# A change to a kernel

A Trainium2 kernel in raw Bass. Each change is traced through the code before it is run; then its result is given, and at the end why.

## The inputs

From the reference program:

~~~python
D_MODEL = 1024
BATCH = 1
SEQ = 512
DEPTH = 1
DEC_BATCH = 8
DEC_SEQ = 1
PAST_LEN = 1024
PAGE_SIZE = 128
N_META = 16
N_HEADS = 8
HEAD_DIM = 64
ATTN_WIDTH = N_HEADS * HEAD_DIM
N_IDX_HEADS = 8
IDX_DIM = 64
TOPK_MAX = 256
N_BUCKETS = 32
MAX_DISTANCE = 128
POOL_WINDOWS = (2, 4, 8, 16)
POOL_GROUPS = 4
POOL_WIDTH = D_MODEL // 2
POOL_GROUP_DIM = POOL_WIDTH // POOL_GROUPS
POOL_STATE = 15
N_EXPERTS = 32
TOP_EXPERTS = 4
D_EXPERT = D_MODEL
SWIGLU_LIMIT = 7.0
SWIGLU_ALPHA = 1.702
MOE_BLOCK = 64
Q_BLOCK = 128
EPS = 1e-6
SEG_WIDTHS = (ATTN_WIDTH, ATTN_WIDTH, ATTN_WIDTH, N_IDX_HEADS * IDX_DIM, IDX_DIM, N_IDX_HEADS, POOL_WIDTH, D_MODEL, D_MODEL)
IN_WIDTH = sum(SEG_WIDTHS)
kernel_name = 'dsa_pool_moe_hybrid_step'
_drawn_inputs = setup_inputs
def setup_inputs(seed: int = 0) -> dict:
    key = jax.random.key(seed)
    ks = jax.random.split(key, 24)
    f32 = jnp.float32
    n_pages = PAST_LEN // PAGE_SIZE
    n_used = DEC_BATCH * n_pages
    n_pool = n_used + n_used // 4
    def nrm(k, shape, scale):
        return jax.random.normal(k, shape, f32) * scale
    return {
        'x_prompt': nrm(ks[0], (BATCH, SEQ, D_MODEL), 1.0),
        'x_sample': nrm(ks[1], (DEC_BATCH, DEC_SEQ, D_MODEL), 1.0),
        'cache_k': nrm(ks[2], (DEPTH, n_pool, PAGE_SIZE, N_HEADS, HEAD_DIM), 1.0),
        'cache_v': nrm(ks[3], (DEPTH, n_pool, PAGE_SIZE, N_HEADS, HEAD_DIM), 1.0),
        'cache_kidx': nrm(ks[4], (DEPTH, n_pool, PAGE_SIZE, IDX_DIM), 1.0),
        'state_pool': nrm(ks[5], (DEPTH, DEC_BATCH, POOL_STATE, POOL_WIDTH), 1.0),
        'page_table': jax.random.permutation(ks[6], n_pool)[:n_used].reshape(DEC_BATCH, n_pages).astype(jnp.int32),
        'meta_tokens': nrm(ks[7], (N_META, D_MODEL), 1.0),
        'rel_bias': nrm(ks[8], (N_BUCKETS, N_HEADS), 0.5),
        'g_mix': 1.0 + nrm(ks[9], (DEPTH, D_MODEL), 0.05),
        'w_in': nrm(ks[10], (DEPTH, D_MODEL, IN_WIDTH), D_MODEL ** -0.5),
        'w_pool_mix': nrm(ks[11], (DEPTH, POOL_GROUPS, POOL_GROUP_DIM, POOL_GROUP_DIM), POOL_GROUP_DIM ** -0.5),
        'pool_scale': 1.0 + nrm(ks[12], (DEPTH, POOL_WIDTH), 0.05),
        'w_br_attn': nrm(ks[13], (DEPTH, ATTN_WIDTH, D_MODEL), ATTN_WIDTH ** -0.5),
        'w_br_pool': nrm(ks[14], (DEPTH, POOL_WIDTH, D_MODEL), POOL_WIDTH ** -0.5),
        'w_out': nrm(ks[15], (DEPTH, D_MODEL, D_MODEL), D_MODEL ** -0.5),
        'g_ffn': 1.0 + nrm(ks[16], (DEPTH, D_MODEL), 0.05),
        'w_router': nrm(ks[17], (DEPTH, D_MODEL, N_EXPERTS), D_MODEL ** -0.5),
        'b_router': nrm(ks[18], (DEPTH, N_EXPERTS), 0.01),
        'w_gate_up': nrm(ks[19], (DEPTH, N_EXPERTS, D_MODEL, 2 * D_EXPERT), D_MODEL ** -0.5),
        'b_gate_up': nrm(ks[20], (DEPTH, N_EXPERTS, 2 * D_EXPERT), 0.01),
        'w_down': nrm(ks[21], (DEPTH, N_EXPERTS, D_EXPERT, D_MODEL), D_EXPERT ** -0.5),
        'b_down': nrm(ks[22], (DEPTH, N_EXPERTS, D_MODEL), 0.01),
        'g_final': 1.0 + nrm(ks[23], (D_MODEL,), 0.05),
    }
def setup_inputs(seed=0):
    import zlib
    import numpy as np
    out = dict(_drawn_inputs(seed))
    spreads = {}
    factors = {'b_gate_up': 8.0, 'b_down': 8.0}
    for name, (base, spread) in spreads.items():
        noise = np.random.default_rng([zlib.crc32(name.encode()), seed]).standard_normal(out[name].shape)
        drawn = base * np.exp(spread * noise) if base else spread * noise
        out[name] = jnp.asarray(drawn.astype(out[name].dtype))
    for name, factor in factors.items():
        out[name] = (out[name] * factor).astype(out[name].dtype)
    return out
~~~

## The kernel

This version passes the check below. Parts that the changes do not touch are left out, as marked.

~~~python
from contextlib import ExitStack
import concourse.bass as bass
import numpy as np
from concourse import mybir
F32 = mybir.dt.float32
BF16 = mybir.dt.bfloat16
I32 = mybir.dt.int32
U32 = mybir.dt.uint32
ALU = mybir.AluOpType
ACT = mybir.ActivationFunctionType
AX = mybir.AxisListType
POOL = mybir.EngineType.Pool
SP = mybir.EngineType.SP
P = 128
D = 1024
KD = D // P
META, SEQ, NS = 16, 512, 8
NP_ = META + SEQ
NT = NP_ + NS
HALF = NT // 2
NTILE = 5
# ... lines 22 to 31 left out
NE, TOPE = 32, 4
CAP = 96
SLOTS = 128
GRP = 32
PASSES = -(-NT // CAP)
SELS = NE + 1
ROUNDS = 3
SEG = 512
# ... lines 40 to 53 left out
def build_step(nc, xT, xnat, consts, g_mix, w_mt, w_wi, w_v, w_mix, pool_scale, w_bra, w_brp, w_out,
# ... lines 55 to 58 left out
    with ctx:
        def sb(name, shape, dt=F32):
            return ctx.enter_context(nc.sbuf_tensor(name, shape, dt))
        def sem(name):
            return ctx.enter_context(nc.semaphore(name))
        def dram(name, shape, dt=F32):
            return nc.dram_tensor(name, shape, dt).ap()
# ... lines 66 to 72 stand in the diff
        KI = sb("region_ki", [P, NT])
        WR = sb("region_w", [P, 4 * 1024])
        cst = sb("cst", [P, C_W])
        ones = sb("ones", [P, P])
# ... lines 77 to 86 left out
        idx_i = [sb(f"idx_i{n}", [P, 1], I32) for n in range(2)]
        cnt_i = sb("cnt_i", [1, 8], I32)
        pt_sb = sb("pt_sb", [1, NS * NPAGE], I32)
        choices = sb("choices", [P, NTILE * SELS * 3])
# ... lines 91 to 97 stand in the diff
            v = region[:, at:at + n]
            names = "abcd"[:len(shape)]
            if len(shape) == 1:
                return v
            return v.rearrange(f"p ({' '.join(names)}) -> p {' '.join(names)}", **dict(zip(names[1:], shape[1:])))
        def slot(n):
            return n * RING
# ... lines 105 to 108 left out
        tokid = cst[:, C_TOK:C_TOK + NTILE]
        trash = cst[:, C_TRASH:C_TRASH + 1]
# ... lines 111 to 123 left out
        attnT = part(X1, 0, 4, NT)
        kiT = KI[:, :]
        vN = part(VN, 0, NTILE, AW)
        wring = part(WR, 0, 4, 1024)
# ... lines 128 to 135 stand in the diff
        wi_sb = part(W6, slot(2) + 3824, KD, H)
        vexp = part(W6, slot(2) + 2208, 2, AW)
        pt = [part(W6, slot(2) + 512 * n, 512) for n in range(4)]
        causal0 = part(W6, slot(2) + 2048, P)
# ... lines 140 to 158 left out
        wo = [part(W6, slot(n), KD, 512) for n in range(2)]
        def xn(t):
            return part(QK, D * t, D) if t < 4 else part(VN, 0, D)
# ... lines 162 to 169 stand in the diff
        rt_log = part(WR, 2048, NTILE, NE)
        rt_eq = part(WR, 2208, NTILE, TOPE, NE)
        rt_eg = part(WR, 2848, NTILE, TOPE, NE)
        rt_m = part(WR, 3488, NTILE, NE)
        rt_g = part(WR, 3648, NTILE, NE)
        rt_e = part(WR, 3808, NTILE, 8)
# ... lines 176 to 189 stand in the diff
        up_t = [part(XR, 2176 + 4 * SEG * n + SEG, SEG) for n in range(2)]
        sg_t = [part(XR, 2176 + 4 * SEG * n + 2 * SEG, SEG) for n in range(2)]
        act_t = [part(XR, 2176 + 4 * SEG * n + 3 * SEG, SEG) for n in range(2)]
        yf = part(W6, 0, NTILE, D)
# ... lines 194 to 209 left out
        gcol = [small(206 + n) for n in range(2)]
        spare = small(208)
        unused = [small(209 + n) for n in range(2)]
        top_v = part(WR, 3936, NTILE, 8)
        top_i = part(WR, 3976, NTILE, 8).bitcast(U32)
        PS = ctx.enter_context(nc.psum_tensor("PS", [P, 8, 512], F32))
        PSF = PS[:, :, :].rearrange("p a b -> p (a b)")
        def bank(n, w=512, at=0):
            return PSF[:, 512 * n + at:512 * n + at + w]
# ... lines 219 to 221 left out
        PTB = [bank(2), bank(3)]
        L_g = [bank(4, 256), bank(5, 256)]
        L_n = [bank(6, 1)[0:32], bank(7, 1)[0:32]]
# ... lines 225 to 239 stand in the diff
        kv_full = [sem(f"kv_full{n}") for n in range(2)]
        r_full = [sem(f"ring_full{n}") for n in range(6)]
        gath = [sem(f"gathered{n}") for n in range(2)]
# ... lines 243 to 258 left out
        def link(eng, ins, name, count):
            count[0] += 1
            ins.then_inc(S[name], 1)
            eng.wait_ge(S[name], count[0])
        block = ctx.enter_context(nc.Block())
        @block.sync
        def _(sp):
            def item(n):
                if n >= 4:
                    sp.wait_ge(S["proj_done"], job_of(n - 4) + 1)
# ... lines 269 to 276 left out
            def pages(n):
                if n >= 2:
                    sp.wait_ge(S["kvu"], n - 1)
# ... lines 280 to 282 left out
                for j, page in enumerate(found):
                    sp.dma_start(kv[n % 2][:, j, :], cache[bass.ds(page, 1)].rearrange("a p x -> (a p) x")).then_inc(kv_full[n % 2], 16)
# ... lines 285 to 287 left out
            sp.dma_start(gmix_sb, g_mix).then_inc(S["gmix_in"], 16)
            sp.dma_start(pt_sb[:, :], page_table).then_inc(S["small_in"], 16)
            sp.dma_start(psc_sb, pool_scale).then_inc(S["small_in"], 16)
            sp.dma_start(wi_sb, w_wi).then_inc(S["small_in"], 16)
# ... lines 292 to 306 stand in the diff
            sp.dma_start(strip, bias_strip).then_inc(S["strip_in"], 16)
            sp.wait_ge(S["dots_ready"], len(DOTS))
            sp.wait_ge(S["zi_set"], 16 * 16)
            sp.dma_start(o_state, state[:, 1:, :]).then_inc(S["out_done"], 16)
# ... lines 311 to 317 stand in the diff
            sp.wait_ge(S["dots_ready"], len(DOTS) + 1)
            sp.dma_start(bias_sb, bias_s).then_inc(S["bias_in"], 16)
# ... lines 320 to 324 left out
            sp.dma_start(o_kT, kT).then_inc(S["out_done"], 16)
            sp.dma_start(o_kiT, kiT[0:64, :]).then_inc(S["out_done"], 16)
            sp.wait_ge(S["pool_done"], PG)
            sp.dma_start(o_v[0:4 * P].rearrange("(t p) x -> p t x", p=P), vN[:, 0:4, :]).then_inc(S["out_done"], 16)
            sp.dma_start(o_v[4 * P:NT], vN[0:TAIL, 4, :]).then_inc(S["vtail_out"], 16)
            sp.wait_ge(S["vtail_out"], 16)
            for b in range(NS):
                sp.dma_start(vexp[8 * (b % 4):8 * (b % 4) + 8, b // 4, :], o_v[NP_ + b].partition_broadcast(8)).then_inc(S["vnew_in"], 16)
# ... lines 333 to 337 left out
            def ring_load(c, e):
                if c < 4:
                    src = w_gu[bass.ds(e, 1), c].rearrange("a p x -> (a p) x")
                else:
# ... lines 342 to 348 stand in the diff
            sp.wait_ge(S["ao_taken"], NTILE)
            for n in range(N_MT + 4 + 3 * KD, ITEMS):
                item(n)
            for t in range(NTILE):
                sp.dma_start(xn(t)[0:TROWS[t]], xnat[t * P:t * P + TROWS[t]]).then_inc(S["xn_in"], 16)
            for c in range(2, 6):
                ring_load(c, 0)
            sp.wait_ge(S["proj_done"], J_A + KD)
            sp.dma_start(gffn, g_ffn.partition_broadcast(P)).then_inc(S["late_in"], 16)
            sp.dma_start(gfin, g_final.partition_broadcast(P)).then_inc(S["late_in"], 16)
            sp.dma_start(rt_br, b_router.partition_broadcast(P)).then_inc(S["late_in"], 16)
            for t in range(NTILE):
                sp.wait_ge(S["dve_taken"], KD + t + 1)
                sp.dma_start(y_acc[t * P:t * P + TROWS[t]], xn(t)[0:TROWS[t]]).then_inc(S["acc_init"], 16)
                sp.wait_ge(S["hf_done"], t + 1)
                sp.dma_start(h_rows[t * P:t * P + TROWS[t]], hf(t)[0:TROWS[t]]).then_inc(S["acc_init"], 16)
            for c in range(2):
                ring_load(c, 0)
# ... lines 367 to 373 stand in the diff
                    sp.wait_ge(S["round_done"], (b * NE + e - 1) * ROUNDS + 1)
                    ring_load(0, e)
                    sp.wait_ge(S["round_done"], (b * NE + e - 1) * ROUNDS + 2)
# ... lines 377 to 384 stand in the diff
            experts(0, 1)
            sp.wait_ge(S["cnt_ready"], 1)
            most = sp.value_load(cnt_i[0:1, 0:1], min_val=0, max_val=NT)
# ... lines 388 to 393 left out
            for t in range(NTILE):
                sp.wait_ge(S["fin_y"], t + 1)
                sp.dma_start(o_y[t * P:t * P + TROWS[t]], yf[0:TROWS[t], t, :]).then_inc(S["out_done"], 16)
            sp.wait_ge(S["out_done"], 16 * (4 + NTILE))
        @block.gpsimd
        def _(po):
            n = [0]
            po.wait_ge(S["cst_in"], 16)
            po.memset(ones[:, :], 1.0).then_inc(S["ones_set"], 1)
            po.memset(eps_t, EPS).then_inc(S["eps_set"], 1)
            po.wait_ge(S["ones_set"], 1)
# ... lines 405 to 407 left out
            for b in range(NS):
                _, found = nc.values_load_multi_w_load_instructions(pt_sb[0:1, NPAGE * b:NPAGE * b + NPAGE], [POOL], min_val=0, max_val=NPOOL - 1)
                for g, page in enumerate(found):
                    lo = 64 * (b % 2)
                    po.dma_start(kidx[lo:lo + 64, b // 2, g * PAGE:g * PAGE + PAGE], cache_kiT[bass.ds(page, 1)].rearrange("a p x -> (a p) x"))\
                        .then_inc(S["kidx_in"], 16)
# ... lines 414 to 422 left out
                po.tensor_copy(kidx[64 * r:64 * r + 64, :, PAST], kiT[64 * r:64 * r + 64, NP_ + r:NT:2]).then_inc(S["kinew_set"], 1)
# ... lines 424 to 429 left out
            po.tensor_scalar(wblk[0:64], wsel, wcol[0:64], None, ALU.mult).then_inc(S["wblk_done"], 1)
# ... lines 431 to 443 left out
            for g in range(PG):
# ... lines 445 to 454 left out
                link(po, po.tensor_tensor(sd, pT[:, g, PAD + NP_:PAD + NT], st[:, :, 14], ALU.add), "po_step", n)
                for k in range(2, w):
                    link(po, po.tensor_tensor(sd, sd, st[:, :, 15 - k], ALU.add), "po_step", n)
                link(po, po.tensor_tensor(src[:, PAD:2 * PAD], src[:, PAD:2 * PAD], rcnt[:, g, :], ALU.mult), "po_step", n)
                link(po, po.tensor_scalar(src[:, 2 * PAD:], src[:, 2 * PAD:], 1.0 / w, None, ALU.mult), "po_step", n)
                po.dma_start(o_pT[:, g, :], pT[:, g, PAD + NP_ - 15:PAD + NT]).then_inc(S["ztmp_in"], 16)
                po.wait_ge(S["ztmp_in"], 16 * (g + 1))
                po.tensor_tensor(pT[:, g, PAD:], src[:, PAD:], pT[:, g, PAD:], ALU.subtract).then_inc(S["pool_done"], 1)
                po.wait_ge(S["pool_done"], g + 1)
# ... lines 464 to 468 left out
            po.wait_ge(S["qz_done"], 1)
            po.memset(qT[0:64], 0.0).then_inc(S["qz_zero"], 1)
            po.wait_ge(S["qz_zero"], 1)
            for d in range(KD):
                po.wait_ge(S["act_taken"], J_GATE + 3 * d + 2)
                po.tensor_tensor(sbb[:, d, :], sbb[:, d, :], btmp, ALU.mult).then_inc(S["b_mult"], 1)
                po.wait_ge(S["b_mult"], d + 1)
# ... lines 476 to 480 left out
            for i, (t, h) in enumerate(HEADS):
                if i == 1:
                    po.wait_ge(S["attn_s_done"], 2)
                if h == 0 and t:
                    po.wait_ge(S["mask_done"], t)
                if i >= 2:
                    po.wait_ge(S["lgp_done"], i - 1)
                r, w = ROWS[t], KEYS[t]
                m = causal0 if t == 0 else score[:, SCORE_AT[t]:SCORE_AT[t] + w]
                po.tensor_tensor(mb[i % 2][0:r, 0:w], m[0:r], strip[0:r, h, 512 - P * t:512 - P * t + w], ALU.add)\
                    .then_inc(S["mb_done"], 1)
                po.wait_ge(S["mb_done"], i + 1)
            po.wait_ge(S["m_done"], KD)
            link(po, po.memset(zrow[0:CAP], 0.0), "po_step", n)
            for a in range(2):
                po.dma_start(y_acc[NT:NT + CAP, 512 * a:512 * a + 512], zrow[0:CAP]).then_inc(scat[a], 16)
                po.wait_ge(scat[a], 16)
# ... lines 498 to 510 stand in the diff
                with po.Fori(0, NE // 2) as i:
                    for u in range(2):
# ... lines 513 to 519 left out
                        po.sem_inc(S["pool_may"], 1)
                        po.indirect_dma_start(y_acc, bass.IndirectOffsetOnAxis(ap=idx_i[u][0:CAP, :], axis=0),
                                              ysc[u][0:CAP], None, compute_op=ALU.add).then_inc(scat[u], 16)
# ... lines 523 to 532 left out
        def _(act):
            def take(j, dst, src, func=ACT.Copy, scale=1.0):
                act.wait_ge(S["proj_done"], j + 1)
# ... lines 536 to 545 left out
            act.wait_ge(S["proj_done"], 1)
# ... lines 547 to 654 left out
            def experts(b):
                hTe_out(b * SELS + 1)
                with act.Fori(0, NE // 2) as i:
                    for u in range(2):
                        e = i * 2 + u
                        ne = b * NE + e
# ... lines 661 to 690 left out
        def _(pe):
# ... lines 692 to 913 left out
            def hf_turn(t):
                r = TROWS[t]
                if t:
                    pe.wait_ge(S["hfT_taken"], t)
                pe.wait_ge(S["hf_done"], t + 1)
                for k in range(KD):
                    mm = pe.transpose(PSF[:, 3072 + r * k:3072 + r * k + r], hf(t)[0:r, P * k:P * k + P], ident[0:r, 0:r])
                mm.then_inc(S["hfT_ready"], 1)
            def route(t):
                r = TROWS[t]
                pe.wait_ge(S["hfT_taken"], t + 1)
                if t >= 2:
                    pe.wait_ge(S["log_taken"], t - 1)
                for k in range(KD):
                    mm = pe.matmul(bank(4 + t % 2, NE)[0:r], hfT[t % 2][:, k, 0:r], wr_sb[:, k, :], start=(k == 0), stop=(k == KD - 1))
                mm.then_inc(S["router_ready"], 1)
            for t in range(NTILE):
# ... lines 931 to 935 left out
                mm.then_inc(S["proj_done"], 1)
# ... lines 937 to 943 left out
            pe.wait_ge(S["m_ready"], 1)
            pe.matmul(bank(6, NE * NTILE), tri, rt_m.rearrange("p t e -> p (t e)"), start=True, stop=False)
            pe.matmul(bank(6, NE * NTILE), ones[:, :], rt_before[:, 0:NTILE, :].rearrange("p t e -> p (t e)"), start=False, stop=True)
            pe.matmul(bank(6, NE, NE * NTILE), ones[:, :], rt_before[:, NTILE, :], start=True, stop=True).then_inc(S["rank_ready"], 1)
            pe.wait_ge(S["gtr_ready"], 1)
            for t in range(4):
                pe.transpose(bank(7, P, P * t)[0:NE], rt_g[:, t, :], ident)
            pe.wait_ge(S["log_taken"], NTILE)
            pe.transpose(bank(5, P)[0:NE], rt_g[:, 4, :], ident).then_inc(S["gtr_ready"], 1)
# ... lines 953 to 959 stand in the diff
                pe.wait_ge(gath[u], half * 16)
                for k in range(KD):
                    mm = pe.transpose(bank(5 + k // 4, CAP, CAP * (k % 4)), xg[u][0:CAP, P * k:P * k + P], ident[0:CAP, 0:CAP])
                mm.then_inc(S["xt_ready"], 1)
            def weights(c):
# ... lines 965 to 975 stand in the diff
                    for j, (q, g) in enumerate(((0, 0), (0, 1), (0, 2), (1, 2))):
                        pe.matmul(bank(3)[GRP * j:GRP * j + GRP], actT[:, k, GRP * g:GRP * g + GRP], w_dn[:, k, 512 * q:512 * q + 512],
                                  start=(k == 0), stop=(k == KD - 1))
            def down_rest(ks):
                for k in ks:
                    for j, (q, g) in enumerate(((2, 0), (2, 1), (3, 0), (3, 1))):
                        mm = pe.matmul(bank(4, 256)[GRP * j:GRP * j + GRP], actT[:, k, GRP * g:GRP * g + GRP], w_dn[:, k, 256 * q:256 * q + 256],
                                       start=(k == 0), stop=(k == KD - 1))
                mm.then_inc(S["down_done"], 1)
            def experts(b):
# ... lines 986 to 999 stand in the diff
                        pe.wait_ge(r_full[2], (ne + 1) * 16)
                        pe.wait_ge(r_full[3], (ne + 1) * 16)
                        gu_round(bank(1), ((2, 0), (2, 1), (2, 2), (3, 2)))
                        gu_round(bank(2), ((1, 0), (1, 1), (3, 0), (3, 1)))
                        pe.wait_ge(S["act_full"], ne * 2 + 1)
# ... lines 1005 to 1011 left out
                        pe.wait_ge(S["actT_ready"], ne * 2 + 1)
                        pe.wait_ge(S["y_ready"], ne + 1)
                        pe.wait_ge(r_full[4], (ne + 1) * 16)
                        down_wide(range(4))
                        pe.wait_ge(S["act_full"], ne * 2 + 2)
# ... lines 1017 to 1020 left out
                        pe.wait_ge(S["actT_ready"], ne * 2 + 2)
                        pe.wait_ge(r_full[5], (ne + 1) * 16)
# ... lines 1023 to 1031 left out
            pe.wait_ge(S["bd_in"], 16)
            pe.wait_ge(S["gT_done"], 1)
            for t in range(NTILE):
# ... lines 1035 to 1038 left out
                mm.then_inc(S["gb_ready"], 1)
        @block.vector
        def _(dve):
            n = [0]
            L = lambda ins: link(dve, ins, "dve_step", n)
            dve.memset(pT[:, :, 0:PAD], 0.0)
            dve.memset(pool_a[:, 0:PAD], 0.0)
# ... lines 1046 to 1057 stand in the diff
            for k in range(KD):
                dve.scalar_tensor_tensor(out=hT[:, k, :], in0=x_in[:, k, :], scalar=gmix_sb[:, k:k + 1], in1=KI[:, :],
                                         op0=ALU.mult, op1=ALU.mult).then_inc(S["h_done"], 1)
            dve.wait_ge(S["act_taken"], J_WI + 1)
            for i, (t, h) in enumerate(DOTS):
                dve.wait_ge(S["relu_done"], i + 1)
# ... lines 1064 to 1066 left out
                if h == 0:
                    dve.tensor_scalar(sc, rl, wi_nat[0:r, t, h:h + 1], None, ALU.mult).then_inc(S["acc_done"], 1)
                else:
                    dve.wait_ge(S["acc_done"], i)
                    dve.scalar_tensor_tensor(out=sc, in0=rl, scalar=wi_nat[0:r, t, h:h + 1], in1=sc,
                                             op0=ALU.mult, op1=ALU.add).then_inc(S["acc_done"], 1)
            dve.wait_ge(S["dots_ready"], len(DOTS) + 2)
            dve.tensor_copy(score_s[0:NS], PSF[0:NS, 4 * 512:4 * 512 + KEYS_S]).then_inc(S["sidx_taken"], 1)
            dve.wait_ge(S["sidx_taken"], 1)
# ... lines 1076 to 1080 left out
            dve.tensor_scalar(score_s[0:NS], score_s[0:NS], (NONCAUSAL + TAKEN) / 2, OUT, ALU.is_gt, ALU.mult).then_inc(S["smask_done"], 1)
            dve.wait_ge(S["Lqk_done"], 1)
            dve.wait_ge(S["slot5_set"], 1)
            dve.wait_ge(S["bias_in"], 16)
# ... lines 1085 to 1088 left out
            dve.tensor_reduce(mx2, lg_s, AX.X, ALU.max).then_inc(S["lgs_done"], 1)
            dve.wait_ge(S["mxT_ready"], 1)
            L(dve.tensor_reduce(mq, bank(7, P)[0:2].rearrange("g (j x) -> g x j", j=4), AX.X, ALU.max))
            dve.tensor_scalar(mq4.rearrange("g (j x) -> g j x", j=4), mq.unsqueeze(1).broadcast_to([2, 4, 32]), -1.0, None, ALU.mult)\
                .then_inc(S["mq_done"], 1)
            dve.wait_ge(S["mb_ready"], 1)
            dve.tensor_copy(nmx2, bank(7, 2, P)).then_inc(S["nmax_s"], 1)
# ... lines 1096 to 1100 left out
                dve.tensor_scalar(sc, sc, (NONCAUSAL + TAKEN) / 2, OUT, ALU.is_gt, ALU.mult).then_inc(S["mask_done"], 1)
# ... lines 1102 to 1105 left out
                dve.tensor_scalar(lg_s[:, g, :], lg_s[:, g, :], rs2[:, g:g + 1], None, ALU.mult).then_inc(S["ps_norm"], 1)
# ... lines 1107 to 1130 left out
                dve.tensor_scalar(p, p, rsum[0:ROWS[t], i:i + 1], None, ALU.mult).then_inc(S["p_norm"], 1)
            for i, (t, h) in enumerate(HEADS):
# ... lines 1133 to 1135 left out
                if i >= 4:
                    dve.wait_ge(S["pt_ready"], i - 3)
                dve.tensor_tensor_reduce(lg[i % 4][0:r, 0:w], SB_[i % 2][0:r, 0:w], mb[i % 2][0:r, 0:w], -1.0, 3.0e38,
                                         ALU.add, ALU.min, nmax[0:r, i:i + 1]).then_inc(S["lgp_done"], 1)
# ... lines 1140 to 1142 left out
            dve.wait_ge(S["b_mult"], KD)
            for d in range(KD):
                j = J_A + d
                dve.wait_ge(S["proj_done"], j + 1)
                m = sga[:, d, :].rearrange("p (a b) -> p a b", a=2)
                dve.tensor_tensor(m, PB[j % 2][:, :, 0:HALF], m, ALU.mult).then_inc(S["dve_taken"], 1)
                dve.wait_ge(S["dve_taken"], d + 1)
                dve.tensor_tensor(sga[:, d, :], sga[:, d, :], sbb[:, d, :], ALU.add).then_inc(S["m_done"], 1)
            def norm_rows(t):
                r = TROWS[t]
                dve.wait_ge(S["row_ms"], 2 * t + 2)
                L(dve.reciprocal(rms[0:r, t:t + 1], rms[0:r, t:t + 1]))
                dve.scalar_tensor_tensor(out=hf(t)[0:r], in0=xn(t)[0:r], scalar=rms[0:r, t:t + 1], in1=gffn[0:r],
                                         op0=ALU.mult, op1=ALU.mult).then_inc(S["hf_done"], 1)
            def find(t):
                r = TROWS[t]
                dve.wait_ge(S["router_ready"], t + 1)
                dve.tensor_tensor(rt_log[0:r, t, :], bank(4 + t % 2, NE)[0:r], rt_br[0:r], ALU.add).then_inc(S["log_taken"], 1)
                dve.wait_ge(S["log_taken"], t + 1)
                L(dve.max(out=top_v[:, t, :], in_=rt_log[:, t, :]))
                L(dve.max_index(out=top_i[:, t, :], in_max=top_v[:, t, :], in_values=rt_log[:, t, :]))
            dve.wait_ge(S["xn_in"], 16 * NTILE)
            for t in range(NTILE):
                j, r = J_WO + t, TROWS[t]
                dve.wait_ge(S["proj_done"], j + 1)
                x1 = xn(t)[0:r].rearrange("p (a b) -> p a b", a=2)
                dve.tensor_tensor(x1, PB[j % 2][0:r], x1, ALU.add).then_inc(S["dve_taken"], 1)
                if t == 0:
                    dve.wait_ge(S["late_in"], 48)
# ... lines 1172 to 1179 stand in the diff
            find(NTILE - 2)
            find(NTILE - 1)
            L(dve.tensor_copy(rt_e, top_i[:, :, :]))
            dve.tensor_tensor(rt_w, top_v[:, :, 0:TOPE], top_v[:, :, 0:1].broadcast_to([P, NTILE, TOPE]), ALU.subtract).then_inc(S["sel_ready"], 1)
# ... lines 1184 to 1188 left out
            for t in range(NTILE):
                ins = dve.tensor_tensor(rt_before[:, t + 1, :], rt_before[:, t, :], rt_m[:, t, :], ALU.add)
                if t < NTILE - 1:
                    L(ins)
            ins.then_inc(S["m_ready"], 1)
            dve.wait_ge(S["sel_ready"], 2)
            L(dve.tensor_reduce(sum4, rt_w, AX.X, ALU.add))
            L(dve.reciprocal(sum4, sum4))
            L(dve.tensor_tensor(rt_w, rt_w, sum4.unsqueeze(2).broadcast_to([P, NTILE, TOPE]), ALU.mult))
# ... lines 1198 to 1204 stand in the diff
                                       op0=ALU.add, op1=ALU.mult))
            L(dve.tensor_scalar(posv[:, :, 0:NE], rt_eg[:, :, 0, :], -1.0, None, ALU.add))
            L(dve.tensor_reduce(rt_cnt[0:1, 0:1], bank(6, NE, NE * NTILE)[0:1], AX.X, ALU.max))
# ... lines 1208 to 1210 left out
            dve.sem_inc(S["cnt_ready"], 1)
            dve.wait_ge(S["gtr_ready"], 2)
            dve.wait_ge(S["hfT_ready"], NTILE)
# ... lines 1214 to 1231 stand in the diff
                with dve.Fori(0, NE // 2) as i:
# ... lines 1233 to 1263 stand in the diff
            experts(0)
            with dve.Fori(1, PASSES) as b:
                with dve.If(b * CAP < most):
                    dve.tensor_scalar(iota_b, iota_b, float(CAP), None, ALU.add).then_inc(S["slots_moved"], 1)
                    dve.wait_ge(S["slots_moved"], b)
                    experts(b)
            def fin_row(t):
# ... lines 1271 to 1273 left out
                dve.scalar_tensor_tensor(out=yf[0:r, t, :], in0=yf[0:r, t, :], scalar=rms2[0:r, t:t + 1], in1=gfin[0:r],
                                         op0=ALU.mult, op1=ALU.mult).then_inc(S["fin_y"], 1)
            for t in range(NTILE):
                r = TROWS[t]
                dve.wait_ge(yf_full[t], 16)
                dve.wait_ge(S["gb_ready"], t + 1)
                y2 = yf[0:r, t, :].rearrange("p (a b) -> p a b", a=2)
                dve.tensor_tensor(y2, PB[t % 2][0:r], y2, ALU.add).then_inc(S["fin_gb"], 1)
# ... lines 1282 to 1308 left out
def kernel(**inputs):
# ... lines 1310 to 1318 left out
    w_mt = np.concatenate([tiles(qi), tiles(np.concatenate([ki, ki], axis=1)), tiles(k), tiles(q), tiles(p), gates])
    def rows4(w):
        return w.reshape(4, P, KD, P).transpose(2, 1, 0, 3).reshape(KD, P, 512)
# ... lines 1322 to 1327 stand in the diff
        "consts": constants(),
        "g_mix": x["g_mix"][0].reshape(KD, P).T,
        "w_mt": w_mt.reshape(-1, P, KD * P),
# ... lines 1331 to 1333 left out
        "pool_scale": x["pool_scale"][0].reshape(PG, P).T,
        "w_bra": rows4(x["w_br_attn"][0]),
        "w_brp": rows4(x["w_br_pool"][0]),
# ... lines 1337 to 1343 stand in the diff
        "g_ffn": x["g_ffn"][0],
        "g_final": x["g_final"],
# ... lines 1346 to 1375 left out
~~~

## The check

Each version is built for the chip and then run in the instruction-level simulator with its race detector on. The run must end, and the outputs must be finite and agree with the reference within bounds. A version can fail by a data race, a semaphore race, a deadlock, NaN or inf, wrong values, a read of memory that it has not written, or a refusal by the build. The simulator fills memory that was never written with NaN and refuses most reads of bytes that still belong to an earlier tile. The race detector takes semaphore waits and drains, with what follows from them, as order. Queue order serves between TensorE's matmuls and transposes, except in the row-tile case below; on another engine it does not order a compute instruction's write after an earlier compute instruction's read, whatever the distance. It also counts as data races, when nothing orders them, two engines on one PSUM bank and 32-partition quadrant, reads included; two matmuls from different row tiles of one tiling mode into one bank and quadrant; and two Pool instructions in which different Q7 cores both read or both write the same 16 partitions, the cores being counted from each operand's start partition. A wait on an engine's compute instruction covers its earlier compute instructions. Most reads of SBUF or PSUM bytes last written under another tensor's name are refused, padding included.

## Change 1, to the kernel above

~~~diff
--- before.py
+++ after.py
@@ -66,7 +66,6 @@
         y_acc = dram("y_acc", (NT + CAP, D))
         h_rows = dram("h_rows", (NT + CAP, D))
         wi_row = dram("wi_row", (NS, H))
-        b_terms = dram("b_terms", (3, NE, 2 * D), BF16)
         W6 = sb("weight_ring", [P, 6 * RING])
         X1 = sb("region_x1", [P, KD * NT])
         X2 = sb("region_x2", [P, KD * NT])
@@ -91,7 +90,7 @@
         with ExitStack() as early:
             HR, QK, QI, VN = [early.enter_context(nc.sbuf_tensor(name, [P, n], F32)) for name, n in
                               (("region_h", KD * NT), ("region_qk", 8 * NT), ("region_qi", 4 * NT), ("region_v", NTILE * AW))]
-        XR = sb("region_experts", [P, 2176 + 9 * SEG])
+        XR = sb("region_experts", [P, 2176 + 14 * SEG])
         actT = sb("act_turned", [P, KD, CAP])
         def part(region, at, *shape):
             n = int(np.prod(shape))
@@ -128,8 +127,6 @@
         w_v_sb = part(W6, slot(5), KD, AW)
         kv = [part(W6, slot(n), NPAGE, AW) for n in range(2)]
         pT = part(W6, slot(2), PG, PAD + NT)
-        b_nat = part(W6, slot(1), SEG)
-        b_cut = [part(W6, slot(1) + SEG + SEG // 2 * n, SEG // 2).bitcast(BF16) for n in range(3)]
         pool_a = part(W6, slot(2) + 2208, PAD + NT)
         pool_b = part(W6, slot(2) + 2760, PAD + NT)
         mix_sb = part(W6, slot(2) + 3312, PG, P)
@@ -162,8 +159,6 @@
         def hf(t):
             return part(X2, D * t, D) if t < 4 else part(VN, D, D)
         zrow = part(VN, 2 * D, 512)
-        b_rows = part(VN, 0, D).bitcast(BF16)
-        pick3 = part(VN, 2 * D, GRP // 2).bitcast(BF16)
         hfT = [part(QI, n * 1024, KD, P) for n in range(2)]
         gffn = part(WR, 0, D)
         gfin = part(WR, D, D)
@@ -176,14 +171,16 @@
         rt_w = part(WR, 3848, NTILE, TOPE)
         rt_br = part(WR, 3872, NE)
         rt_cnt = part(WR, 3904, NE)
-        rt_before = part(XR, 0, NTILE + 1, NE)
+        rt_before = part(XR, 1024, NTILE + 1, NE)
         posv = part(X1, 4 * D, NTILE, SELS)
-        gx = part(choices, 0, NTILE, SELS, 3)
+        gx = choices[:, :].bitcast(BF16).rearrange("p (t e x) -> p t e x", t=NTILE, e=SELS)
         gT = part(X2, 700, NTILE, P)
         bd_sb = part(X2, 1340, D)
         xg = [part(X1, D * n, D) for n in range(2)]
         ysc = [part(X1, D * (2 + n), D) for n in range(2)]
-        cmpm = [part(XR, NTILE * SLOTS * n, NTILE, SLOTS) for n in range(2)]
+        cmpm = [part(XR, NTILE * SLOTS // 2 * n, NTILE * SLOTS // 2).bitcast(BF16).rearrange("p (t s) -> p t s", t=NTILE) for n in range(2)]
+        b_rows = part(XR, 2176 + 8 * SEG, ROUNDS * SEG)
+        b_wide = part(XR, 2176 + 11 * SEG, ROUNDS, SEG)
         hTe = part(XR, 1280, KD, CAP)
         iota_b = part(XR, 2048, SLOTS)
         gate_t = [part(XR, 2176 + 4 * SEG * n, SEG) for n in range(2)]
@@ -225,15 +222,15 @@
         O_g = [bank(5), bank(6)]
         AO = [bank(4), bank(5)]
         names = """Lqk_done acc_done acc_init actT_ready act_full act_taken all_added ao_taken as_ready
-        attn_s_done b_kept b_mult b_rows_in b_split bd_in bgu_in bias_in causal_done clamp_done cmp_ready
+        attn_s_done b_mult b_rows_in b_wide_done bd_in bias_in biased causal_done clamp_done cmp_ready
         cnt_ready cst_in dots_ready down_done dve_step dve_taken eps_set exp_done exps_done fin_gb fin_rs
-        fin_sq fin_y gT_done gated gb_ready gmix_in gtr_ready hTe_ready h_done hfT_ready hfT_taken hf_done
-        idx_ready kidx_in kinew_set kvu late_in lgp_done lgs_done log_taken m_done m_ready mask_done mb_done
-        mb_ready mq_done mxT_ready nmax_s og_ready om_done ones_set out_done p_norm po_step pool_done pool_may
-        pool_pad proj_done psT_ready ps_norm pt_ready pt_taken ptz_done pv_pair qi_zero qz_done qz_zero
-        rank_ready relu_done round_done router_ready row_ms rows_zero s_ready sel_ready sidx_taken sig_done
+        fin_sq fin_y gT_done gated gb_ready gcol_set gmix_in gtr_ready hTe_ready h_done hfT_ready hfT_taken
+        hf_done idx_ready kidx_in kinew_set kvu late_in lgp_done lgs_done log_taken m_done m_ready mask_done
+        mb_done mb_ready mq_done mxT_ready nmax_s og_ready om_done ones_set out_done p_norm po_step pool_done
+        pool_may pool_pad proj_done psT_ready ps_norm pt_ready pt_taken ptz_done pv_pair qi_zero qz_done
+        qz_zero rank_ready relu_done round_done router_ready row_ms s_ready sel_ready sidx_taken sig_done
         slot5_set slot_ready slots_moved small_in smask_done sq_done stT_in strip_in sums_ready turned
-        unused_done up_done vnew_in vtail_out wblk_done wcol_in wi_out wo0_in wo1_in wv_in xn_in xt_ready
+        unused_done up_full vnew_in vtail_out wblk_done wcol_in wi_out wo0_in wo1_in wv_in xn_in xt_ready
         y_ready zero_rows zi_set zq_done zq_zero ztmp_in""".split()
         S = {n: sem(n) for n in names}
         w_full = [sem(f"w_full{n}") for n in range(4)]
@@ -292,15 +289,11 @@
             sp.dma_start(mix_sb, w_mix).then_inc(S["small_in"], 16)
             sp.dma_start(wr_sb[:, :, :], w_router).then_inc(S["small_in"], 16)
             sp.dma_start(bias_new, bias_n).then_inc(S["small_in"], 16)
-            sp.dma_start(b_nat, b_gu).then_inc(S["bgu_in"], 16)
             for n in range(4):
                 item(n)
             sp.wait_ge(S["small_in"], 96)
             sp.wait_ge(S["h_done"], KD)
             sp.dma_start(stT, stateT).then_inc(S["stT_in"], 16)
-            sp.wait_ge(S["b_split"], 3)
-            for n in range(3):
-                sp.dma_start(b_terms[n].rearrange("e (c x) -> (e c) x", x=SEG), b_cut[n]).then_inc(S["b_kept"], 16)
             sp.dma_start(w_v_sb, w_v).then_inc(S["wv_in"], 16)
             for n in range(4, 9):
                 item(n)
@@ -311,7 +304,6 @@
             for n in range(9, 12):
                 item(n)
             pages(0)
-            sp.wait_ge(S["b_kept"], 48)
             pages(1)
             for n in range(12, N_MT):
                 item(n)
@@ -342,7 +334,7 @@
                     src = w_down[bass.ds(e, 1), c - 4].rearrange("a p x -> (a p) x")
                 sp.dma_start(W6[:, slot(c):slot(c + 1)], src).then_inc(r_full[c], 16)
             def bias_load(e):
-                sp.dma_start(b_rows[0:3, :], b_terms[:, bass.ds(e, 1), :].rearrange("t a x -> t (a x)")).then_inc(S["b_rows_in"], 16)
+                sp.dma_start(b_rows[0:P:GRP, :], b_gu[bass.ds(e, 1)].rearrange("a j x -> (a j) x")).then_inc(S["b_rows_in"], 16)
             sp.wait_ge(S["kvu"], 2 * NS)
             sp.dma_start(wo[0], w_out[0]).then_inc(S["wo0_in"], 16)
             sp.dma_start(wo[1], w_out[1]).then_inc(S["wo1_in"], 16)
@@ -367,7 +359,7 @@
             sp.wait_ge(S["acc_init"], 16 * 2 * NTILE)
             sp.wait_ge(S["hfT_ready"], NTILE)
             sp.dma_start(bd_sb[0:NE], b_down).then_inc(S["bd_in"], 16)
-            sp.wait_ge(S["rows_zero"], 1)
+            sp.wait_ge(S["gT_done"], 1)
             bias_load(0)
             def experts(b, first):
                 with sp.Fori(first, NE) as e:
@@ -377,8 +369,9 @@
                     ring_load(2, e)
                     sp.wait_ge(S["round_done"], (b * NE + e - 1) * ROUNDS + 3)
                     ring_load(1, e)
+                    ring_load(3, e)
+                    sp.wait_ge(S["b_wide_done"], b * NE + e)
                     bias_load(e)
-                    ring_load(3, e)
                     for c in range(2):
                         sp.wait_ge(S["down_done"], (b * NE + e - 1) * 2 + c + 1)
                         ring_load(4 + c, e)
@@ -498,13 +491,11 @@
                 po.dma_start(h_rows[NT:NT + CAP, 512 * a:512 * a + 512], zrow[0:CAP]).then_inc(S["zero_rows"], 16)
             po.wait_ge(S["zero_rows"], 32)
             po.wait_ge(S["acc_init"], 16 * 2 * NTILE)
-            po.memset(b_rows, 0.0).then_inc(S["rows_zero"], 1)
-            link(po, po.memset(pick3, 0.0), "po_step", n)
-            po.memset(pick3[0:3], 1.0).then_inc(S["rows_zero"], 1)
             def gather(b, e, u):
                 po.wait_ge(S["idx_ready"], b * SELS + e + 1)
                 po.sem_inc(S["pool_may"], 1)
-                po.indirect_dma_start(xg[u][0:CAP], None, h_rows, bass.IndirectOffsetOnAxis(ap=idx_i[u][0:CAP, :], axis=0))\
+                po.indirect_dma_start(xg[u][0:CAP], None, h_rows, bass.IndirectOffsetOnAxis(ap=idx_i[u][0:CAP, :], axis=0),
+                                      bounds_check=NT - 1, oob_is_err=False)\
                     .then_inc(gath[u], 16)
             def experts(b):
                 gather(b, 0, 0)
@@ -953,7 +944,7 @@
             def pick(n, e, u):
                 pe.wait_ge(S["cmp_ready"], n)
                 for t in range(NTILE):
-                    mm = pe.matmul(bank(6, 3, 400 + 8 * u), cmpm[u][:, t, :], gx[:, t, bass.ds(e, 1), :].rearrange("p a x -> p (a x)"),
+                    mm = pe.matmul(bank(6, 6, 400 + 8 * u), cmpm[u][:, t, :], gx[:, t, bass.ds(e, 1), :].rearrange("p a x -> p (a x)"),
                                    start=(t == 0), stop=(t == NTILE - 1))
                 mm.then_inc(S["slot_ready"], 1)
             def turn_rows(n, half, u):
@@ -965,11 +956,9 @@
                 return W6[:, slot(c):slot(c + 1)].rearrange("p (k x) -> p k x", k=KD)
             w_dn = W6[:, slot(4):slot(6)].rearrange("p (k x) -> p k x", k=KD)
             def gu_round(out, units):
-                for j, (c, g) in enumerate(units):
-                    pe.matmul(out[GRP * j:GRP * j + GRP], pick3[:, :], b_rows[:, SEG * c:SEG * c + SEG], start=True, stop=False)
                 for k in range(KD):
                     for j, (c, g) in enumerate(units):
-                        mm = pe.matmul(out[GRP * j:GRP * j + GRP], hTe[:, k, GRP * g:GRP * g + GRP], weights(c)[:, k, :], start=False, stop=(k == KD - 1))
+                        mm = pe.matmul(out[GRP * j:GRP * j + GRP], hTe[:, k, GRP * g:GRP * g + GRP], weights(c)[:, k, :], start=(k == 0), stop=(k == KD - 1))
                 mm.then_inc(S["round_done"], 1)
             def down_wide(ks):
                 for k in ks:
@@ -986,14 +975,12 @@
                 pick(b * SELS + 1, 0, 0)
                 turn_rows(b * SELS + 1, b * (NE // 2 + 1) + 1, 0)
                 pe.wait_ge(S["gT_done"], 1)
-                pe.wait_ge(S["rows_zero"], 2)
                 with pe.Fori(0, NE // 2) as i:
                     for u in range(2):
                         e = i * 2 + u
                         ne = b * NE + e
                         pe.wait_ge(r_full[0], (ne + 1) * 16)
                         pe.wait_ge(r_full[1], (ne + 1) * 16)
-                        pe.wait_ge(S["b_rows_in"], (ne + 1) * 16)
                         pe.wait_ge(S["hTe_ready"], b * SELS + e + 1)
                         gu_round(bank(0), ((0, 0), (0, 1), (0, 2), (1, 2)))
                         pick(b * SELS + e + 2, e + 1, 1 - u)
@@ -1046,12 +1033,6 @@
             dve.memset(pool_b[:, 0:PAD], 0.0).then_inc(S["pool_pad"], 1)
             for hp in range(2):
                 dve.memset(qi_v[hp][64 - 64 * hp:128 - 64 * hp], 0.0).then_inc(S["qi_zero"], 1)
-            dve.wait_ge(S["bgu_in"], 16)
-            dve.tensor_copy(b_cut[0], b_nat).then_inc(S["b_split"], 1)
-            for n_ in range(2):
-                dve.wait_ge(S["b_split"], n_ + 1)
-                L(dve.tensor_tensor(b_nat, b_nat, b_cut[n_], ALU.subtract))
-                dve.tensor_copy(b_cut[n_ + 1], b_nat).then_inc(S["b_split"], 1)
             dve.wait_ge(S["act_taken"], 1)
             L(dve.reciprocal(KI[:, :], KI[:, :]))
             dve.wait_ge(S["gmix_in"], 16)
@@ -1172,8 +1153,10 @@
                     L(dve.memset(rt_log, 0.0))
                     L(dve.memset(posv, -1.0))
                     L(dve.memset(gx, 0.0))
-                    L(dve.tensor_copy(gx[:, :, 0:NE, 0], tokid.unsqueeze(2).broadcast_to([P, NTILE, NE])))
-                    L(dve.memset(gx[:, :, 0:NE, 1], 1.0))
+                    L(dve.tensor_copy(gx[:, :, 0:NE, 0], tokid[:, 0:1].unsqueeze(2).broadcast_to([P, NTILE, NE])))
+                    for t_ in range(1, NTILE):
+                        L(dve.memset(gx[:, t_, 0:NE, 1], float(t_)))
+                    L(dve.memset(gx[:, :, 0:NE, 2], 1.0))
                 norm_rows(t)
                 if t >= 2:
                     find(t - 2)
@@ -1198,7 +1181,10 @@
             L(dve.tensor_tensor(rt_eg, rt_eq, rt_w.unsqueeze(3).broadcast_to([P, NTILE, TOPE, NE]), ALU.mult))
             dve.tensor_reduce(rt_g, rt_eg.rearrange("p t k e -> p t e k"), AX.X, ALU.add).then_inc(S["gtr_ready"], 1)
             dve.wait_ge(S["gtr_ready"], 1)
-            L(dve.tensor_copy(gx[:, :, 0:NE, 2], rt_g))
+            L(dve.tensor_copy(gx[:, :, 0:NE, 3], rt_g))
+            L(dve.tensor_tensor(rt_eg[:, :, 1, :], rt_g, gx[:, :, 0:NE, 3], ALU.subtract))
+            L(dve.tensor_copy(gx[:, :, 0:NE, 4], rt_eg[:, :, 1, :]))
+            L(dve.tensor_tensor(gx[:, :, 0:NE, 5], rt_eg[:, :, 1, :], gx[:, :, 0:NE, 4], ALU.subtract))
             dve.wait_ge(S["m_ready"], 1)
             dve.wait_ge(S["rank_ready"], 1)
             L(dve.scalar_tensor_tensor(out=rt_eg[:, :, 0, :], in0=bank(6, NTILE * NE).rearrange("p (t e) -> p t e", t=NTILE), scalar=1.0, in1=rt_m,
@@ -1214,18 +1200,22 @@
             dve.wait_ge(S["acc_init"], 16 * 2 * NTILE)
             L(dve.tensor_copy(gT[0:NE, 0:4, :], bank(7)[0:NE].rearrange("p (t x) -> p t x", t=4)))
             L(dve.tensor_copy(gT[0:NE, 4, :], bank(5, P)[0:NE]))
+            L(dve.memset(b_rows, 0.0))
             dve.memset(act_t[1][64:P], 0.0).then_inc(S["gT_done"], 1)
             def compare(e, u):
                 dve.tensor_tensor(cmpm[u], iota_b.unsqueeze(1).broadcast_to([P, NTILE, SLOTS]),
                                   posv[:, :, bass.ds(e, 1)].broadcast_to([P, NTILE, SLOTS]), ALU.is_equal).then_inc(S["cmp_ready"], 1)
             def index(nsel, u):
                 dve.wait_ge(S["slot_ready"], nsel)
-                sl = bank(6, 3, 400 + 8 * u)
-                dve.scalar_tensor_tensor(out=unused[u][0:CAP], in0=trash[0:CAP], scalar=sl[0:CAP, 1:2], in1=trash[0:CAP], op0=ALU.mult, op1=ALU.subtract)\
+                sl = bank(6, 6, 400 + 8 * u)
+                dve.scalar_tensor_tensor(out=unused[u][0:CAP], in0=trash[0:CAP], scalar=sl[0:CAP, 2:3], in1=trash[0:CAP], op0=ALU.mult, op1=ALU.subtract)\
                     .then_inc(S["unused_done"], 1)
-                dve.wait_ge(S["unused_done"], nsel)
-                dve.tensor_tensor(idx_i[u][0:CAP, :], sl[0:CAP, 0:1], unused[u][0:CAP], ALU.subtract)
-                dve.tensor_copy(gcol[u], sl[:, 2:3]).then_inc(S["idx_ready"], 1)
+                dve.wait_ge(S["unused_done"], 2 * nsel - 1)
+                dve.scalar_tensor_tensor(out=unused[u][0:CAP], in0=sl[0:CAP, 1:2], scalar=-float(P), in1=unused[u][0:CAP], op0=ALU.mult, op1=ALU.add)\
+                    .then_inc(S["unused_done"], 1)
+                dve.wait_ge(S["unused_done"], 2 * nsel)
+                dve.tensor_tensor(idx_i[u][0:CAP, :], sl[0:CAP, 0:1], unused[u][0:CAP], ALU.subtract).then_inc(S["idx_ready"], 1)
+                dve.tensor_reduce(gcol[u], sl[:, 3:6], AX.X, ALU.add).then_inc(S["gcol_set"], 1)
             def experts(b):
                 compare(0, 0)
                 index(b * SELS + 1, 0)
@@ -1233,31 +1223,43 @@
                     for u in range(2):
                         e = i * 2 + u
                         ne = b * NE + e
+                        dve.wait_ge(S["b_rows_in"], (ne + 1) * 16)
                         compare(e + 1, 1 - u)
+                        dve.stream_shuffle(b_wide.rearrange("p r x -> p (r x)"), b_rows, [0] * GRP).then_inc(S["b_wide_done"], 1)
+                        dve.wait_ge(S["b_wide_done"], ne + 1)
                         dve.wait_ge(S["round_done"], ne * ROUNDS + 1)
-                        dve.tensor_scalar(gate_t[0], bank(0), 7.0, None, ALU.min).then_inc(S["clamp_done"], 1)
+                        dve.tensor_tensor(gate_t[0], bank(0), b_wide[:, 0, :], ALU.add).then_inc(S["biased"], 1)
+                        dve.wait_ge(S["biased"], ne * 4 + 1)
+                        dve.tensor_scalar(gate_t[0], gate_t[0], 7.0, None, ALU.min).then_inc(S["clamp_done"], 1)
                         if u == 0:
                             dve.wait_ge(scat[1], (b * (NE // 2) + i + 1) * 16)
                         else:
                             dve.wait_ge(scat[0], (b * (NE // 2) + i + 2) * 16)
                         index(b * SELS + e + 2, 1 - u)
+                        dve.wait_ge(S["gcol_set"], b * SELS + e + 1)
                         dve.wait_ge(S["sig_done"], ne * 2 + 1)
                         dve.scalar_tensor_tensor(out=gate_t[0], in0=gate_t[0], scalar=gcol[u], in1=sg_t[0], op0=ALU.mult, op1=ALU.mult)\
                             .then_inc(S["gated"], 1)
                         dve.wait_ge(S["round_done"], ne * ROUNDS + 2)
-                        dve.tensor_scalar(up_t[0], bank(1), 7.0, -7.0, ALU.min, ALU.max).then_inc(S["up_done"], 1)
+                        dve.tensor_tensor(up_t[0], bank(1), b_wide[:, 1, :], ALU.add).then_inc(S["biased"], 1)
+                        dve.wait_ge(S["biased"], ne * 4 + 2)
+                        dve.tensor_scalar(up_t[0], up_t[0], 7.0, -7.0, ALU.min, ALU.max).then_inc(S["up_full"], 1)
                         dve.wait_ge(S["gated"], ne * 2 + 1)
-                        dve.wait_ge(S["up_done"], ne * 2 + 1)
+                        dve.wait_ge(S["up_full"], ne * 2 + 1)
                         dve.scalar_tensor_tensor(out=act_t[0], in0=up_t[0], scalar=1.0, in1=gate_t[0], op0=ALU.add, op1=ALU.mult)\
                             .then_inc(S["act_full"], 1)
                         dve.wait_ge(S["round_done"], ne * ROUNDS + 3)
-                        dve.tensor_scalar(gate_t[1][0:64], bank(2)[0:64], 7.0, None, ALU.min).then_inc(S["clamp_done"], 1)
-                        dve.tensor_scalar(up_t[1][0:64], bank(2)[64:P], 7.0, -7.0, ALU.min, ALU.max).then_inc(S["up_done"], 1)
+                        dve.tensor_tensor(gate_t[1][0:64], bank(2)[0:64], b_wide[0:64, 2, :], ALU.add).then_inc(S["biased"], 1)
+                        dve.wait_ge(S["biased"], ne * 4 + 3)
+                        dve.tensor_scalar(gate_t[1][0:64], gate_t[1][0:64], 7.0, None, ALU.min).then_inc(S["clamp_done"], 1)
+                        dve.tensor_tensor(up_t[1][0:64], bank(2)[64:P], b_wide[64:P, 2, :], ALU.add).then_inc(S["biased"], 1)
+                        dve.wait_ge(S["biased"], ne * 4 + 4)
+                        dve.tensor_scalar(up_t[1][0:64], up_t[1][0:64], 7.0, -7.0, ALU.min, ALU.max).then_inc(S["up_full"], 1)
                         dve.wait_ge(S["sig_done"], ne * 2 + 2)
                         dve.scalar_tensor_tensor(out=gate_t[1][0:64], in0=gate_t[1][0:64], scalar=gcol[u][0:64], in1=sg_t[1][0:64],
                                                  op0=ALU.mult, op1=ALU.mult).then_inc(S["gated"], 1)
                         dve.wait_ge(S["gated"], ne * 2 + 2)
-                        dve.wait_ge(S["up_done"], ne * 2 + 2)
+                        dve.wait_ge(S["up_full"], ne * 2 + 2)
                         dve.scalar_tensor_tensor(out=act_t[1][0:64], in0=up_t[1][0:64], scalar=1.0, in1=gate_t[1][0:64],
                                                  op0=ALU.add, op1=ALU.mult).then_inc(S["act_full"], 1)
             most = dve.value_load(cnt_i[0:1, 0:1], min_val=0, max_val=NT)
@@ -1322,6 +1324,7 @@
     i = np.arange(P)
     strip = x["rel_bias"][buckets(512 + i[:, None] - np.arange(STRIP)[None, :])].transpose(0, 2, 1)
     dist = PAST - (256 * (i[:, None] // 32) + np.arange(256)[None, :])
+    bgu = x["b_gate_up"][0].reshape(NE, 4, SEG)
     arrays = {
         "xT": rows.T.reshape(KD, P, NT).transpose(1, 0, 2),
         "xnat": rows,
@@ -1337,7 +1340,7 @@
         "w_out": x["w_out"][0].reshape(KD, P, 2, 512).transpose(2, 1, 0, 3),
         "w_router": x["w_router"][0].reshape(KD, P, NE).transpose(1, 0, 2),
         "b_router": x["b_router"][0],
-        "b_gu": x["b_gate_up"][0].reshape(P, SEG),
+        "b_gu": bgu[:, ((0, 2, 1), (0, 2, 1), (0, 2, 3), (1, 3, 3))].reshape(NE, 4, ROUNDS * SEG),
         "w_gu": x["w_gate_up"][0].reshape(NE, KD, P, 4, SEG).transpose(0, 3, 2, 1, 4).reshape(NE, 4, P, RING),
         "w_down": x["w_down"][0].reshape(NE, 2, 4, P, D).transpose(0, 1, 3, 2, 4).reshape(NE, 2, P, RING),
         "b_down": x["b_down"][0],
~~~

### Trace

1. The diff in its own order.
- `b_terms` in DRAM is removed. `XR` grows from 2176 + 9·512 = 6784 to 9344 words. `b_nat`, `b_cut` and `pick3` go, and `b_rows` moves from `VN` to `XR`.
- `rt_before` moves to `XR` 1024. `gx` becomes bf16 with 6 columns, and `cmpm` becomes bf16 at half size. `b_wide` is new.
- Semaphores: `b_kept`, `b_split`, `bgu_in`, `rows_zero`, `up_done` go; `b_wide_done`, `biased`, `gcol_set`, `up_full` come.
- SP: the split-bias traffic goes. `bias_load` targets partitions 0, 32, 64, 96 and waits on `gT_done` or `b_wide_done`.
- Pool: three memsets go, and `gather` gains `bounds_check=NT - 1`.
- PE: `pick` writes 6 columns of bank 6. `gu_round` drops the bias matmul and uses `start=(k == 0)`. Two waits go.
- DVE: `gx` filling, `index`, a shuffle, biased adds, new waits.
- Host: `b_gu` is reordered.

2. `XR` layout. `cmpm` covers 0..640 and `rt_before` 1024..1216. `hTe` covers 1280..2048, `iota_b` 2048..2176, and the two tile sets 2176..6272. `b_rows` is 6272..7808 and `b_wide` 7808..9344. No overlap, and the end equals the allocation. `choices` holds 5·33·3 = 495 words, which is 990 bf16 = 5·33·6.

3. Does the larger `XR` collide with early tensors? It follows the closed `early` stack, whose sizes are 4288, 4288, 2144 and 2560 words, 13280 in all. `XR` plus `actT` needs 9344 + 768 = 10112, so that space holds them. If placed from the start of that space, `b_rows` lies over `xn(1..3)` and `b_wide` over the end of `QK` and part of `hfT[0]`. DVE waits `acc_init` at 160 before the `b_rows` memset; those DMAs followed `hf_done`, which covers the last `xn` reads. `find(4)` waits `router_ready` 5, which covers PE's `hfT` reads. Closed under that placement.

4. Bias path. `L(dve.memset(b_rows, 0.0))` precedes the `gT_done` increment, SP waits `gT_done` before `bias_load(0)`, and DVE waits `b_rows_in` 16 before the shuffle. With mask `[0] * GRP` every quadrant takes its own first partition. Columns by quadrant are (0,2,1), (0,2,1), (0,2,3), (1,3,3). The rounds use (0,0,0,1), (2,2,2,3), (1,1,3,3), which agree.

5. Can the bias waits deadlock? For ne=1, SP waits `round_done` 3, then `b_wide_done` 1, and raises `b_rows_in` to 32. DVE needs 32 at the top of ne=1. PE's third round of ne=0 needs weights, `hTe`, `cmp_ready` 2, which DVE raises behind `b_rows_in` 16, and earlier work, so nothing loops back. A middle trip, ne=16, waits `b_wide_done` 16 and then 272. The last, ne=31, waits 31 and then 512. A second pass starts from `b_wide_done` 32. Only one bias load is in flight. Closed.

6. Reuse of `b_wide` and `gate_t`. The four adds raise `biased` to ne·4+4, and each value is waited by DVE before the next shuffle. In-place clamps follow those waits. `gate_t[0]` is rewritten after `round_done` ne·3+1, which PE reaches after the earlier `act_full`. The add reading `bank(2)[64:P]` and `b_wide[64:P, 2, :]` has one PSUM input and matching start partitions. `up_full` gets two increments per expert, matching its waits. Closed.

7. `gu_round` flags. Each unit owns a 32-partition quadrant. The Trainium skill on PSUM says a first matmul clears the bank's bits only in the quadrants it writes, so interleaved starts do not disturb each other.

8. Index values. Column 0 holds p, column 1 holds t, column 2 holds 1, all exact in bf16. A filled slot gives 0 − 128t, then p + 128t; an empty slot gives `trash`. The gate is split into three bf16 terms and summed in fp32. Correct.

9. Do skipped gather rows leave unwritten bytes? `xg` spans `X1` 0..2048, inside `attnT` at 0..2144, so those words held attention output. The gate of an empty slot is 0. Finite on the printed lines, though the lines filling `attnT` are left out.

10. `index` formerly put `idx_ready` on the last instruction, the `gcol` copy out of bank 6. Now `dve.tensor_tensor(idx_i[u]...)` carries `.then_inc(S["idx_ready"], 1)`, and only afterwards does `dve.tensor_reduce(gcol[u], sl[:, 3:6], ...)` read bank 6 on all 128 partitions. Who else uses bank 6 after `idx_ready`? `turn_rows` waits only `gath[u]` and transposes into `bank(5 + k // 4, CAP, CAP * (k % 4))`. For k = 4..7 that is bank 6, columns 0..384, all 128 partitions.

11. First trip, b=0. DVE runs `compare(0, 0)`, then `index(1, 0)`: `slot_ready` 1, `unused_done` 1 and 2, `idx_ready` 1, then the reduce with `gcol_set` 1. Pool's `gather(0, 0, 0)` waits `idx_ready` 1 and raises `gath[0]` to 16. PE runs `pick(1, 0, 0)` and then `turn_rows(1, 1, 0)`, waiting `gath[0]` 16. A wait on the `idx_i` write covers earlier DVE work, not the reduce behind it. `gcol_set` is waited only by DVE in the printed lines. So PE writes bank 6 with no order against the reduce.

12. Does another wait close it? PE's `gT_done` wait comes after `turn_rows` and was raised before `index`. `cmp_ready` 2, which would cover the reduce, is waited only in the later `pick` inside the loop. The DMA's duration is not an order. In-loop turns stand in left-out lines; any that follow the `act_full` wait are covered, since that increment is later on DVE. The first turn remains open. Disjoint columns do not help: the Trainium skill on PSUM states that an engine read and a TensorE write on one bank and quadrant collide even at disjoint columns, and the check counts them as a race.

13. Weighing. The index arithmetic, bias broadcast and space close. The gather bound closes on printed lines. The unordered pair of step 11 exists on every schedule that reaches the experts and comes before any possible value error. A data race report on PSUM bank 6, between the `gcol` reduce and the first `turn_rows` transposes, is the expected failure.

Verdict before the run: it fails with a data race (chance of passing: 14 in 100).

### Result

The version failed with a data race.

~~~text
PsumBankConflict: PSUM bank conflict (core 0): PE WRITE(PS) and the earlier DVE READ(PS) both use PSUM bank 6, partitions 0-31, and nothing orders them: the earlier instruction is DVE instruction #515 and engine PE is only synchronized with DVE instructions through #514.
Prior Instruction I-8375 : DVE TensorReduce out=[dt.float32@smalls_set+206:[[212, 128], [1, 1]]] in=[dt.float32@PS_set+3475:[[4096, 128], [1, 3]]] op=AluOpType.add axis=AxisListType.X  update:S[gcol_set]++1
Current Instruction I-6248 :  PE Matmult out=[dt.float32@PS_set+3072:[[4096, 128], [1, 96]]] in=[dt.float32@cst_set:[[667, 96], [1, 96]], dt.float32@region_x1_set+512:[[4288, 96], [1, 128]]] start_tensor_calc=True stop_tensor_calc=True is_transpose=True tile_size=(128, 128) tile_position=(0, 0) 
~~~

## Trying a fix

Steps 10 to 12 found this fault. The message's DVE instruction #515 is the `gcol` reduce raising `gcol_set`; PE knows DVE only through #514, the `idx_i` write raising `idx_ready`. I-6248 is a transpose at PS 3072, bank 6. The increment that PE's chain follows must come after both reads.

~~~diff
--- before.py
+++ after.py
@@ -1215,6 +1215,6 @@
                     .then_inc(S["unused_done"], 1)
                 dve.wait_ge(S["unused_done"], 2 * nsel)
+                dve.tensor_reduce(gcol[u], sl[:, 3:6], AX.X, ALU.add).then_inc(S["gcol_set"], 1)
                 dve.tensor_tensor(idx_i[u][0:CAP, :], sl[0:CAP, 0:1], unused[u][0:CAP], ALU.subtract).then_inc(S["idx_ready"], 1)
-                dve.tensor_reduce(gcol[u], sl[:, 3:6], AX.X, ALU.add).then_inc(S["gcol_set"], 1)
             def experts(b):
                 compare(0, 0)
~~~

With the reduce first, `idx_ready` covers both reads of bank 6, and Pool's gather carries that order through `gath[u]` to `turn_rows`. Each instruction keeps its own increment, so no count moves and the `gcol_set` wait still holds. No address changes. The remaining risk is a fault that the early stop hid: the space under the larger `XR`, rows of `xg` skipped by the bounded gather, or the strided bias load. The printed lines show none, so passing is likely. Chance of passing: 77 in 100.

The patched version passed the check.

The pass confirms that `idx_ready` behind the reduce orders bank 6 in the simulator; the patched version was not run on a chip. It cures the fault and keeps the change, giving up only the overlap of the reduce with Pool's gather. "must come after both reads" is too strong: a PE wait on `gcol_set` before `turn_rows` would order the reduce too.

## Why change 1 failed

The PSUM page and the check go by bank and quadrant, so the disjoint columns of `sl[:, 3:6]` and the transposes did not separate them. Before the change the `gcol` copy, the last read of `sl`, itself carried `idx_ready`, so the gather and the transposes behind it came after every DVE read of that selection. On a chip the PSUM page gives a collision error and wrong data if the two accesses overlap in time; the gather in between makes overlap unlikely, yet in the failing version nothing orders it.

The trace in hindsight. Steps 10 to 12 decided it, and they hold. Step 3 is false where it says that the `acc_init` DMAs followed `hf_done`: only the `h_rows` DMAs wait for their own tile's `hf_done`, while the `y_acc` DMAs, which read `xn(t)`, wait for `dve_taken`. Its order still stands, since the wait at 160 counts both kinds. Step 3 also rested on an assumed placement ("if placed from the start of that space"), step 9 on left-out `attnT` lines, and step 12 on left-out loop turns. The pass of the patched version bears out, for the simulator only, that the larger `XR` and the skipped rows of `xg` do no harm, though not the placement itself, and it clears the in-loop turns with the reduce moved; in-loop turns in the failing order were not run to.

To carry over. When an instruction is split and its semaphore increment goes to the first part, check whether a later part still uses memory which the waiter, even through Pool and a DMA, lets another engine overwrite. If it does, that overwrite needs some other order behind the later part; in PSUM the check goes by bank and quadrant, not by columns.
